# A change to a kernel

A Trainium2 kernel in raw Bass. Each change is traced through the code before it is run; then its result is given, and at the end why.

## The inputs

From the reference program:

~~~python
D_MODEL = 1024
BATCH = 1
SEQ = 512
DEPTH = 2
CHUNK = 64
Q_BLOCK = 128
N_MIXERS = 3
D_FF = 2816
EPS = 1e-6
A_HEADS = 8
A_KV_HEADS = 2
A_GROUP = A_HEADS // A_KV_HEADS
A_HEAD_DIM = 128
IDX_HEADS = 8
IDX_DIM = 64
TOPK_MAX = 256
A_SIZES = (A_HEADS * A_HEAD_DIM, A_KV_HEADS * A_HEAD_DIM, A_KV_HEADS * A_HEAD_DIM, IDX_HEADS * IDX_DIM, IDX_DIM, IDX_HEADS)
B_HEADS = 8
B_HEAD_DIM = 128
B_SIZES = (B_HEADS * B_HEAD_DIM, B_HEADS * B_HEAD_DIM, B_HEADS * B_HEAD_DIM, B_HEADS, B_HEADS * B_HEAD_DIM)
C_HEADS = 4
C_KEY_DIM = D_MODEL // 2
C_VAL_DIM = D_MODEL
C_HK = C_KEY_DIM // C_HEADS
C_HV = C_VAL_DIM // C_HEADS
C_GATE_RANK = 16
C_GATE_TAU = 16.0
C_SIZES = (C_KEY_DIM, C_KEY_DIM, C_VAL_DIM, C_VAL_DIM, C_GATE_RANK)
N_A = len(range(0, DEPTH, N_MIXERS))
N_B = len(range(1, DEPTH, N_MIXERS))
N_C = len(range(2, DEPTH, N_MIXERS))
kernel_name = "hybrid_dsa_fox_gla_macaron_adaln"
_drawn_inputs = setup_inputs
def setup_inputs(seed: int = 0) -> dict:
    key = jax.random.key(seed)
    ks = jax.random.split(key, 24)
    nrm = lambda k, shape, s: jax.random.normal(k, shape, jnp.float32) * s
    D = D_MODEL
    return {
        "x": nrm(ks[0], (BATCH, SEQ, D), 1.0),
        "c": nrm(ks[1], (BATCH, D), 1.0),
        "mod_w": nrm(ks[2], (DEPTH, D, 9 * D), 0.5 * D ** -0.5),
        "mod_b": nrm(ks[3], (DEPTH, 9 * D), 0.02),
        "ffn1_w_gu": nrm(ks[4], (DEPTH, D, 2 * D_FF), D ** -0.5),
        "ffn1_w_down": nrm(ks[5], (DEPTH, D_FF, D), D_FF ** -0.5),
        "ffn2_w_gu": nrm(ks[6], (DEPTH, D, 2 * D_FF), D ** -0.5),
        "ffn2_w_down": nrm(ks[7], (DEPTH, D_FF, D), D_FF ** -0.5),
        "post_gain": 1.0 + nrm(ks[8], (DEPTH, D), 0.02),
        "dsa_w_in": nrm(ks[9], (N_A, D, sum(A_SIZES)), D ** -0.5),
        "dsa_q_gain": 1.0 + nrm(ks[10], (N_A, A_HEAD_DIM), 0.02),
        "dsa_k_gain": 1.0 + nrm(ks[11], (N_A, A_HEAD_DIM), 0.02),
        "dsa_w_out": nrm(ks[12], (N_A, A_HEADS * A_HEAD_DIM, D), (A_HEADS * A_HEAD_DIM) ** -0.5),
        "fox_w_in": nrm(ks[13], (N_B, D, sum(B_SIZES)), D ** -0.5),
        "fox_f_bias": jax.random.uniform(ks[14], (N_B, B_HEADS), jnp.float32, 1.0, 4.0),
        "fox_q_gain": 1.0 + nrm(ks[15], (N_B, B_HEAD_DIM), 0.02),
        "fox_k_gain": 1.0 + nrm(ks[16], (N_B, B_HEAD_DIM), 0.02),
        "fox_w_out": nrm(ks[17], (N_B, B_HEADS * B_HEAD_DIM, D), (B_HEADS * B_HEAD_DIM) ** -0.5),
        "gla_w_in": nrm(ks[18], (N_C, D, sum(C_SIZES)), D ** -0.5),
        "gla_w_gate_up": nrm(ks[19], (N_C, C_GATE_RANK, C_KEY_DIM), C_GATE_RANK ** -0.5),
        "gla_b_gate": nrm(ks[20], (N_C, C_KEY_DIM), 0.1),
        "gla_o_gain": 1.0 + nrm(ks[21], (N_C, C_HV), 0.02),
        "gla_w_out": nrm(ks[22], (N_C, C_VAL_DIM, D), C_VAL_DIM ** -0.5),
    }
def setup_inputs(seed=0):
    import zlib
    import numpy as np
    out = dict(_drawn_inputs(seed))
    spreads = {}
    factors = {'dsa_q_gain': 8.0, 'dsa_k_gain': 8.0, 'fox_q_gain': 21.596, 'fox_k_gain': 8.0}
    for name, (base, spread) in spreads.items():
        noise = np.random.default_rng([zlib.crc32(name.encode()), seed]).standard_normal(out[name].shape)
        drawn = base * np.exp(spread * noise) if base else spread * noise
        out[name] = __import__('jax').numpy.asarray(drawn.astype(out[name].dtype))
    for name, factor in factors.items():
        out[name] = (out[name] * factor).astype(out[name].dtype)
    return out
~~~

## The kernel

This version passes the check below. Parts that the changes do not touch are left out, as marked.

~~~python
from contextlib import ExitStack
import concourse.bass as bass
from concourse import mybir
from concourse.alu_op_type import AluOpType as ALU
F32 = mybir.dt.float32
F32R = mybir.dt.float32r
BF16 = mybir.dt.bfloat16
ACT = mybir.ActivationFunctionType
P = 128
D = 1024
SEQ = 512
KT = D // P
NB = SEQ // P
D_FF = 2816
FF_TILES = D_FF // P
THIRDS = [(0, 8), (8, 8), (16, FF_TILES - 16)]
EPS = 1e-6
HEADS = 8
# ... lines 19 to 24 left out
EARLY = 6
# ... lines 26 to 29 left out
RING = 4
# ... lines 31 to 38 left out
KEYS = 1280
# ... lines 40 to 50 left out
AHEAD_ST = [1, 1, 2, 2, 3, 3, 5, 5, 6, 6]
AHEAD_OF = [range(0, 4), range(4, 6), range(6, 10), range(0)]
FFN_TILES = [MOD_FIRST, MOD_FIRST + 48, MOD_FIRST + 96, 2 * MOD_COLS]
def third_units(f, t):
    base = FFN_BASE[f] + sum(2 * THIRDS[u][1] + KT for u in range(t))
    return base, base + 2 * THIRDS[t][1]
HALF = SEQ // 2
WHOLE = KT // 2
LAST_DOWN = third_units(3, 2)[1]
def up_tiles(f, t, pair):
# ... lines 61 to 63 left out
    first = FFN_TILES[f] + per_third * t + 2 * pair
    return range(first, first + 2)
def down_tiles(f, t, d):
    if f >= 2 or t == 2:
# ... lines 68 to 73 stand in the diff
    return 3 * min(J, HEADS) + NB * max(J - HEADS, 0)
def build(nc, xt, cvec, columns, mod_t, w_units, out):
    ctx = ExitStack()
    with ctx:
        def sb(name, shape, dt=F32):
            return ctx.enter_context(nc.sbuf_tensor(name, shape, dt))
        def sem(name):
            return ctx.enter_context(nc.semaphore(name))
        wraw = sb("wraw", [P, RING, KT, P])
        whi = sb("whi", [P, RING, KT, P], F32R)
        wlo = sb("wlo", [P, RING, KT, P], F32R)
        xT = sb("xT", [P, KT, SEQ])
        h_hi = sb("h_hi", [P, KT, SEQ], F32R)
        h_lo = sb("h_lo", [P, KT, SEQ], F32R)
        hid_hi = sb("hid_hi", [P, KT, SEQ], F32R)
        hid_lo = sb("hid_lo", [P, KT, SEQ], F32R)
        mod_tile = sb("mod_tile", [P, D])
        cond = sb("cond", [P, D])
        act_tmp = sb("act_tmp", [P, 2, SEQ])
        dve_tmp = sb("dve_tmp", [P, 2, SEQ])
        sq = sb("sq", [P, 2, SEQ])
        ssum = sb("ssum", [P, SEQ])
# ... lines 96 to 114 left out
        rowsum = sb("rowsum", [P, 4, NB])
        rowinv = sb("rowinv", [P, 4, NB])
# ... lines 117 to 127 stand in the diff
            return arena[:, at:at + n]
        mod_slot = [piece(D * n, D) for n in range(6)] + [mod_tile[:, :], act_tmp.rearrange("p a n -> p (a n)")]
        ring_slot = [mod_tile[:, :]] + [piece(n * D, D) for n in (2, 3, 4)]
# ... lines 131 to 154 left out
        fox_qk = piece(0, 2 * SEQ).rearrange("p (t n) -> p t n", t=2)
        fox_vT = piece(1024, SEQ)
        fox_sig = piece(1536, 2 * SEQ).rearrange("p (t n) -> p t n", t=2)
        fox_nb = piece(2560, 2 * SEQ).rearrange("p (t n) -> p t n", t=2)
# ... lines 159 to 164 stand in the diff
            return ap.rearrange("q (p b) -> q b p", b=NB)
        low = [ctx.enter_context(nc.psum_tensor(f"bank{i}", [P, SEQ], F32)) for i in range(4)]
        middle = ctx.enter_context(nc.psum_tensor("bank45", [P, 2, SEQ], F32))
        high = [ctx.enter_context(nc.psum_tensor(f"bank{i}", [P, SEQ], F32)) for i in (6, 7)]
        bank = [b[:, :] for b in low] + [middle[:, n, :] for n in range(2)] + [b[:, :] for b in high]
# ... lines 170 to 175 left out
        FOX_S_BANK, FOX_VB, FOX_OUT = (4, 5, 6, 2), 3, (0, 1, 4, 3, 0, 1, 4, 3)
# ... lines 177 to 184 left out
        raw_in = [sem(f"raw_in{s}") for s in range(RING)]
        hi_ready, lo_ready, unit_done, evicted = sem("hi_ready"), sem("lo_ready"), sem("unit_done"), sem("evicted")
# ... lines 187 to 196 left out
        normed, h_rounded, h_ready = sem("normed"), sem("h_rounded"), sem("h_ready")
        act_out, hid_rounded, hid_ready = sem("act_out"), sem("hid_rounded"), sem("hid_ready")
# ... lines 199 to 204 left out
        shift_summed = sem("shift_summed")
        linked = sem("linked")
        iq_rounded, ik_rounded, ik_split = sem("iq_rounded"), sem("ik_rounded"), sem("ik_split")
        iw_ready = sem("iw_ready")
        ik_spread, iw_turned, dots_done, relu_ready, relu_used = (
            sem("ik_spread"), sem("iw_turned"), sem("dots_done"), sem("relu_ready"), sem("relu_used"))
        qk_sq, qk_stat, k_ready = sem("qk_sq"), sem("qk_stat"), sem("k_ready")
        root_out, root_in, cum_out = sem("root_out"), sem("root_in"), sem("cum_out")
        nb_in = [sem("nb_in0"), sem("nb_in1")]
        v_turned, v_rounded, v_ready = sem("v_turned"), sem("v_rounded"), sem("v_ready")
        q_rounded, q_split, qk_normed, qk_rounded = sem("q_rounded"), sem("q_split"), sem("qk_normed"), sem("qk_rounded")
        s_done, masked, negmax_ready, exp_done, p_ready = (
            sem("s_done"), sem("masked"), sem("negmax_ready"), sem("exp_done"), sem("p_ready"))
        p_turned, pt_rounded, pt_ready = sem("p_turned"), sem("pt_rounded"), sem("pt_ready")
        inverted, pv_done, gated = sem("inverted"), sem("pv_done"), sem("gated")
        fox_turned, fox_rounded, fox_split = sem("fox_turned"), sem("fox_rounded"), sem("fox_split")
        fz_ready, ls_ready, cum_ready = sem("fz_ready"), sem("ls_ready"), sem("cum_ready")
# ... lines 222 to 227 stand in the diff
        def ahead_first(a):
# ... lines 229 to 238 left out
        def tokens(h):
            return slice(0, SEQ) if h is None else slice(h * HALF, (h + 1) * HALF)
        def adds(d, h):
            return 7 * (SUMS_BEFORE[7] - 1) + d + (3 if h else 0)
        @block.sync
# ... lines 244 to 250 stand in the diff
                    sp.wait_ge(mod_done, t - MOD_SLOTS + 1)
                sp.dma_start(tile_slot(t), mod_t[first_tile(t), :, :]).then_inc(first_in[t % MOD_SLOTS], 16)
            def load_ahead(a):
                sp.dma_start(ahead[a % 2], w_units[AHEAD_UNITS[a], :, :]).then_inc(ahead_in[a % 2], 16)
            for k in range(KT):
                sp.dma_start(xT[:, k, :], xt[k, :, :]).then_inc(x_in[k], 16)
# ... lines 257 to 266 left out
            for f in range(4):
                for t, (f0, k) in enumerate(THIRDS):
                    up, down = third_units(f, t)
# ... lines 270 to 288 left out
            for h in range(2):
                for d in range(0, KT, 1 + h):
                    sp.wait_ge(posted, KT * (h + 1) + d + 1)
                    sp.dma_start(out[d, :, h * HALF:(h + 1) * HALF], xT[:, d, h * HALF:(h + 1) * HALF]).then_inc(stored, 16)
            sp.wait_ge(stored, 32 * KT)
        @block.gpsimd
        def _(pool):
# ... lines 296 to 303 left out
                               pattern=[[-1, P]], channel_multiplier=1).then_inc(const_ready, 1)
# ... lines 305 to 315 stand in the diff
                pool.tensor_tensor(wlo[:, s, :, :], wraw[:, s, :, :], whi[:, s, :, :].bitcast(F32), ALU.subtract)\
                    .then_inc(lo_ready, 1)
            for k in range(KT):
# ... lines 319 to 322 left out
                pool.tensor_tensor(h_lo[:, k, :], sq[:, k % 2, :], h_hi[:, k, :].bitcast(F32), ALU.subtract)\
# ... lines 324 to 330 stand in the diff
            def lo(n):
                pool.wait_ge(hi_ready, n + 1)
                pool.wait_ge(lo_ready, n)
                pool.tensor_tensor(wlo[:, n % RING, :, :], wraw[:, n % RING, :, :],
# ... lines 335 to 341 stand in the diff
            pool.wait_ge(root_out, 16)
# ... lines 343 to 345 left out
            for j in range(HEADS):
                if j == 3:
                    for g in range(KV_HEADS):
                        pool.wait_ge(qk_rounded, g + 1)
# ... lines 350 to 361 stand in the diff
                pool.wait_ge(inverted, j + 1)
                pool.wait_ge(p_ready, NB)
# ... lines 364 to 385 stand in the diff
                pool.wait_ge(root_out, 16 * (j + 2))
# ... lines 387 to 389 left out
                if j == 0:
                    pool.wait_ge(cum_ready, 1)
                    pool.dma_start(cum_rows[:, :], cum[0:HEADS, :]).then_inc(cum_out, 16)
                    pool.wait_ge(cum_out, 16)
# ... lines 394 to 400 stand in the diff
        ROOTS_BEFORE = list(range(8))
        LAST_UNIT = {st: down + KT + 3 for st, down in (
            (1, third_units(0, 2)[1]), (2, DSA_BASE + 17), (3, third_units(1, 2)[1]), (5, third_units(2, 2)[1]),
            (6, FOX_BASE + 33), (7, third_units(3, 2)[1]))}
        @block.scalar
        def _(act):
            def hi(s, i=0):
                if s >= UNITS:
# ... lines 409 to 416 stand in the diff
                    act.wait_ge(first_added, k - 2)
                act.activation(ssum[:, :] if k == 0 else sq[:, k % 2, :], xT[:, k, :], ACT.Square).then_inc(sq_ready, 1)
            def square(st, d):
                if d == 0:
                    act.wait_ge(stat_done, SUMS_BEFORE[st])
                    act.activation(ssum[:, :], xT[:, 0, :], ACT.Square).then_inc(sq_ready, 1)
                else:
                    if d >= 3:
                        act.wait_ge(ssum_added, 7 * (SUMS_BEFORE[st] - 1) + d - 2)
                    act.activation(sq[:, d % 2, :], xT[:, d, :], ACT.Square).then_inc(sq_ready, 1)
            def round_h(st, s):
                v, sh, _ = modulation(st)
                for k in range(KT):
                    if k == 1:
                        act.wait_ge(normed, KT * v + 2)
                        act.activation(ssum[:, :], bank[RB], ACT.Copy).then_inc(rb_kept, 1)
# ... lines 433 to 443 left out
            def first_h(k):
                act.wait_ge(normed, k + 1)
                if k >= 2:
                    act.wait_ge(h_ready, k - 1)
# ... lines 448 to 450 left out
                act.activation(h_hi[:, k, :], sq[:, k % 2, :], ACT.Copy).then_inc(h_rounded, 1)
            def ffn(f, st):
                for t, (f0, k) in enumerate(THIRDS):
                    up, down = third_units(f, t)
                    gate_first = t == 2
                    def up_body(up, i, h0, early=False):
                        for q in range(2):
                            s = up + 2 * q
                            if early and q == 0:
                                act.wait_ge(evicted, s + 1)
                                act.activation(act_tmp[:, 0, :], sq[:, 0, :], ACT.Silu, bias=shift_at(FFN_ST[f], 0),
                                               scale=1.0).then_inc(act_out, 1)
                                act.wait_ge(early_gated, f)
# ... lines 464 to 470 stand in the diff
                            if gate_first:
# ... lines 472 to 483 stand in the diff
                            up_body(up + 4, i, 2)
                    else:
                        with act.Fori(0, k // 2) as i:
                            up_body(up, i, 0)
# ... lines 488 to 493 left out
            def gain_square(d):
                if d >= 3:
                    act.wait_ge(gsum_added, d - 2)
                dst = gain_sum if d == 0 else gain_sq[:, d % 2, :]
                act.activation(dst, xT[:, d, :], ACT.Square, scale=gains[:, d:d + 1]).then_inc(gsq_ready, 1)
# ... lines 499 to 524 left out
            def down_stats(down, st):
                if st not in NORM:
                    last_stats(down)
                    return
                for d in range(KT):
                    act.wait_ge(evicted, down + d + 1)
                    square(st, d)
                    if st == 3:
                        gain_square(d)
                    v, _, column = modulation(st)
                    if d == 0:
                        act.wait_ge(shift_ready, v)
                    act.activation(h_hi[:, d, :], xT[:, d, :], ACT.Copy, scale=column[:, d:d + 1])\
                        .then_inc(early_rounded, 1)
                    hi(down + d + 4)
# ... lines 540 to 725 left out
        def _(dve):
# ... lines 727 to 729 left out
                ins.then_inc(linked, 1)
                dve.wait_ge(linked, links[0])
# ... lines 732 to 740 stand in the diff
                    dve.wait_ge(first_in[t % MOD_SLOTS], 16 * (t // MOD_SLOTS + 1))
# ... lines 742 to 744 left out
                src = tile_slot(t)
# ... lines 746 to 749 left out
            def add_sq(st, d):
                if 1 <= d:
# ... lines 752 to 754 left out
                    dve.tensor_tensor(ssum[:, :], ssum[:, :], sq[:, d % 2, :], ALU.add).then_inc(ssum_added, 1)
# ... lines 756 to 774 left out
            def last_roots(h):
# ... lines 776 to 778 left out
                dve.tensor_scalar(v, bank[OB][:, at], 1.0 / D, EPS, ALU.mult, ALU.add).then_inc(var_ready, 1)
# ... lines 780 to 786 left out
                dve.tensor_tensor(root[:, 0, 1, at], y, root[:, 0, 0, at].bitcast(F32), ALU.subtract)\
                    .then_inc(root_ready, 1)
# ... lines 789 to 795 stand in the diff
                    at = tokens(h)
# ... lines 797 to 799 left out
                    dve.tensor_tensor(ssum[:, at], ssum[:, at], sq[:, d % 2, at], ALU.add).then_inc(ssum_added, 1)
# ... lines 801 to 841 left out
            def prepare(st):
                v, base, _ = modulation(st)
# ... lines 844 to 849 left out
            def shift_sum(a):
                _, base, _ = modulation(AHEAD_ST[a])
                src = ahead[a % 2].rearrange("p (k n) -> p k n", k=KT)
# ... lines 853 to 857 left out
            def early_lower(st, d):
                v, _, column = modulation(st)
# ... lines 860 to 880 left out
            def norm(st, s, take_early, late=False):
# ... lines 882 to 912 left out
                dve.wait_ge(h_ready, KT * (v + 1))
            def make_gate(layer, which):
                base = MOD_COLS * layer + 3 * KT * which + 2 * KT
# ... lines 916 to 922 stand in the diff
                                         op0=ALU.mult, op1=ALU.add).then_inc(evicted, 1)
            def add_gain(d):
                if d >= 1:
# ... lines 926 to 928 left out
                    dve.tensor_tensor(gain_sum, gain_sum, gain_sq[:, d % 2, :], ALU.add).then_inc(gsum_added, 1)
            def down_stats(down, st, g):
                for d in range(KT):
                    add_x(down + d, d, 0, g, OUT_BANK[st][d] if st in OUT_BANK else None)
                    if d == 0:
                        prepare(st)
                    add_sq(st, d - 1)
                    if st == 3:
                        add_gain(d - 1)
                    if 1 <= d < KT - 1:
                        lo(down + d + 3)
                        early_lower(st, d - 1)
                add_sq(st, KT - 1)
                if st == 3:
                    add_gain(KT - 1)
                early_lower(st, KT - 2)
                early_lower(st, KT - 1)
# ... lines 946 to 948 left out
            def ffn(f, st):
                for t, (f0, k) in enumerate(THIRDS):
                    up, down = third_units(f, t)
                    tile0 = HID_BASE[("ffn", f)] + f0
# ... lines 953 to 958 stand in the diff
                            dve.scalar_tensor_tensor(out=dve_tmp[:, 0, :], in0=sq[:, 1, :], scalar=shift_at(FFN_ST[f], 1),
                                                     in1=act_tmp[:, 0, :], op0=ALU.add, op1=ALU.mult)\
                                .then_inc(early_gated, 1)
# ... lines 962 to 973 stand in the diff
                            for a in AHEAD_OF[f]:
# ... lines 975 to 986 left out
                        make_gate(f // 2, 2 * (f % 2))
# ... lines 988 to 994 stand in the diff
                        last_down(down, gate)
                    else:
                        down_stats(down, st, gate)
# ... lines 998 to 1282 left out
        def _(pe):
# ... lines 1284 to 1287 left out
            def with_lo(dst, s, k, lo_, last):
                return pe.matmul(dst, whi[:, s % RING, k, :], lo_, start=False, stop=last)
            def keep_warm(n):
# ... lines 1291 to 1297 stand in the diff
                    if ready is not None:
                        pe.wait_ge(hid_rounded, ready + k + 1)
                    with_hi(dst, s, k, A_hi[:, k, :], k == 0)
                    if ready is not None:
                        pe.wait_ge(hid_ready, ready + k + 1)
                    ins = with_lo(dst, s, k, A_lo[:, k, :], k == K - 1)
                ins.then_inc(unit_done, 1)
            def begin(s, free):
                pe.wait_ge(lo_ready, s + 1)
                pe.wait_ge(evicted, free)
            def section(s, dst, k0, k1, A_hi, A_lo, hid=None, v=None):
                for k in range(k0, k1):
                    if v is not None:
                        pe.wait_ge(h_ready, KT * v + k + 1)
                    if hid is not None:
                        pe.wait_ge(hid_rounded, hid + k + 1)
                    with_hi(dst, s, k, A_hi[:, k, :], k == 0)
                    if hid is not None:
                        pe.wait_ge(hid_ready, hid + k + 1)
                    ins = with_lo(dst, s, k, A_lo[:, k, :], k == KT - 1)
# ... lines 1318 to 1324 stand in the diff
                    if v is not None:
                        pe.wait_ge(h_rounded, KT * v + k + 1)
                    for q in range(2):
                        with_hi(bank[banks[q]][:, :], s + q, k, h_hi[:, k, :], k == 0)
                    if v is not None:
                        pe.wait_ge(h_ready, KT * v + k + 1)
# ... lines 1331 to 1336 stand in the diff
                        column = root[:, j % 2, part, at + b:at + b + 1].broadcast_to([P, P])
                        ins = pe.matmul(dst[:, b * P:(b + 1) * P], column, ident_r[:, :], start=(part == 0),
# ... lines 1339 to 1354 left out
            def shift_columns(st):
                first = AHEAD_ST.index(st)
                n = 2 if st == 3 else 4
                pe.wait_ge(shift_summed, first + n)
                for u in range(n):
                    pe.matmul(bank[SHIFT_BANK][:, u:u + 1], wsum[:, u, :], ones[:, 0:1], start=(u == 0), stop=True,
                              skip_group_check=True)
# ... lines 1362 to 1389 left out
            def ffn(f, st=None):
                v = NORM[st][0] if f else None
                for t, (f0, k) in enumerate(THIRDS):
                    up, down = third_units(f, t)
                    def up_body(up, i, first):
                        for q in range(2):
                            s = up + 2 * q
                            if first and q == 0:
# ... lines 1398 to 1404 stand in the diff
                            up_body(up, 0, True)
                        with pe.Fori(0, k // 2 - 1) as i:
                            up_body(up + 4, i, False)
                    else:
                        with pe.Fori(0, k // 2) as i:
                            up_body(up, i, False)
                    tile0 = HID_BASE[("ffn", f)] + f0
                    def down_body(i, q0, n):
# ... lines 1413 to 1419 stand in the diff
                        last_down(down, k, tile0)
                    else:
                        down_body(0, 0, KT)
            def last_down(down, K, tile0):
# ... lines 1424 to 1433 left out
                def last_spread(h):
# ... lines 1435 to 1439 left out
                                            start=(part == 0), stop=(part == 1))
# ... lines 1441 to 1447 stand in the diff
                            pe.wait_ge(hid_rounded, tile0 + k + 1)
                        with_hi(bank[s % 4][:, at], s, k, hid_hi[:, k, at], k == 0)
                        if d == 0:
                            pe.wait_ge(hid_ready, tile0 + k + 1)
# ... lines 1452 to 1454 left out
                    ins.then_inc(unit_done, 1)
# ... lines 1456 to 1494 left out
            def first_units():
# ... lines 1496 to 1504 left out
                for k in range(KT):
                    last = part(0, k)
# ... lines 1507 to 1679 left out
            def fox_score(j):
                pe.wait_ge(k_ready, 4 + 2 * j)
                pe.wait_ge(scaled, NB * j)
                for b in range(NB):
                    w = (b + 1) * P
                    dst = bank[FOX_S_BANK[b]]
# ... lines 1686 to 1738 left out
HID_BASE = {("ffn", 0): 0, "dsa": 22, ("ffn", 1): 30, ("ffn", 2): 52, "fox": 74, ("ffn", 3): 82}
# ... lines 1740 to 1792 left out
~~~

## The check

Each version is built for the chip and then run in the instruction-level simulator with its race detector on. The run must end, and the outputs must be finite and agree with the reference within bounds. A version can fail by a data race, a semaphore race, a deadlock, NaN or inf, wrong values, a read of memory that it has not written, or a refusal by the build. The simulator fills memory that was never written with NaN and refuses most reads of bytes that still belong to an earlier tile. The race detector takes semaphore waits and drains, with what follows from them, as order. Queue order serves between TensorE's matmuls and transposes, except in the row-tile case below; on another engine it does not order a compute instruction's write after an earlier compute instruction's read, whatever the distance. It also counts as data races, when nothing orders them, two engines on one PSUM bank and 32-partition quadrant, reads included; two matmuls from different row tiles of one tiling mode into one bank and quadrant; and two Pool instructions in which different Q7 cores both read or both write the same 16 partitions, the cores being counted from each operand's start partition. A wait on an engine's compute instruction covers its earlier compute instructions. Most reads of SBUF or PSUM bytes last written under another tensor's name are refused, padding included.

## Change 1, to the kernel above

~~~diff
--- before.py
+++ after.py
@@ -68,6 +68,33 @@
         return range(0)
     first = FFN_TILES[f] + 24 * t + 16 + d
     return range(first, first + 1)
+SUM_FFN = (3,)
+PLAIN_PAIRS = 4
+SUM_PAIRS = [third_units(f, t)[0] + 2 * n for f in SUM_FFN for t in range(3)
+             for n in range(0 if t else PLAIN_PAIRS, THIRDS[t][1])]
+PRODUCTS = 7
+def job(s):
+    return s + (PRODUCTS - 2) * sum(a < s for a in SUM_PAIRS)
+def summed(s):
+    return s in SUM_PAIRS or s - 1 in SUM_PAIRS
+def part_of(s, p):
+    return (third_start(s) + p // 2) % RING, 4 * (p % 2)
+def third_start(s):
+    return max(third_units(f, t)[0] for f in range(4) for t in range(3) if third_units(f, t)[0] <= s)
+def split_free(s):
+    if not summed(s - RING):
+        return job(s - RING) + 1
+    last = max(a for a in SUM_PAIRS if a < s)
+    return job(last) + min(2 * (s - last - 2) + 2, PRODUCTS)
+def part_free(s, p):
+    if s - 2 in SUM_PAIRS:
+        return job(s - 2) + p + 1
+    return job(s - RING + p // 2) + 1
+def raw_free(s):
+    a = s - RING
+    if not summed(a):
+        return job(a) + 1
+    return job(a) + PRODUCTS - 1 if a in SUM_PAIRS else job(a - 1) + PRODUCTS
 def dot_at(m):
     return m % 3 + 1, 2 * (m // 6) + m % 2
 def turned_before(J):
@@ -117,11 +144,14 @@
         iw = sb("iw", [P, NB * 8])
         top8 = sb("top8", [P, 8])
         deviation = sb("deviation", [P, NB])
-        qk = sb("qk", [P, 4, SEQ], F32R)
-        pt_hi = sb("pt_hi", [P, KEYS], F32R)
-        pt_lo = sb("pt_lo", [P, KEYS], F32R)
-        v_hi = sb("v_hi", [P, 2, NB, P], F32R)
-        v_lo = sb("v_lo", [P, 2, NB, P], F32R)
+        mix = sb("mix", [P, 4 * SEQ + 2 * KEYS + 4 * NB * P], F32R)
+        def mixed(at, n):
+            return mix[:, at:at + n]
+        qk = mixed(0, 4 * SEQ).rearrange("p (t n) -> p t n", t=4)
+        pt_hi, pt_lo = mixed(4 * SEQ, KEYS), mixed(4 * SEQ + KEYS, KEYS)
+        v_hi, v_lo = (mixed(4 * SEQ + 2 * KEYS + n * 2 * NB * P, 2 * NB * P)
+                      .rearrange("p (g b n) -> p g b n", g=2, b=NB) for n in range(2))
+        t_hi, t_lo = ([mixed(D * (3 * n + m), D).rearrange("p (k n) -> p k n", k=4) for m in range(3)] for n in range(2))
         ARENA = 6400
         arena = sb("arena", [P, ARENA])
         def piece(at, n):
@@ -159,6 +189,30 @@
         fox_S = [piece(3584, KEYS), piece(4864, KEYS)]
         cum = piece(4864, SEQ)
         fox_kb, dsa_kb = sq[:, 1, :], pt_lo[:, 0:KV_HEADS * SEQ].bitcast(F32)
+        hsum = piece(0, KT * SEQ).rearrange("p (k n) -> p k n", k=KT)
+        wcomb = piece(KT * SEQ, 4 * SEQ).rearrange("p (w k n) -> p w k n", w=4, k=4)
+        x_keep = (sq[:, 0, 0:HALF], piece(KT * SEQ + 4 * SEQ, HALF))
+        u2, u3, z_keep = sq[:, 0, HALF:SEQ], sq[:, 1, 0:HALF], sq[:, 1, HALF:SEQ]
+        ups = ssum[:, :]
+        first, second = slice(0, HALF), slice(HALF, SEQ)
+        low_k, high_k = slice(0, 4), slice(4, KT)
+        T_SUMS = ((hsum[:, low_k, first], t_hi[0], t_lo[0]), (hsum[:, low_k, second], t_hi[2], t_lo[2]),
+                  (hsum[:, high_k, second], t_hi[1], t_lo[1]),
+                  (hsum[:, high_k, first], h_hi[:, low_k, second], h_lo[:, low_k, second]))
+        MOVING = ((h_hi[:, low_k, first], h_lo[:, low_k, first]), (t_hi[1], t_lo[1]), (t_hi[0], t_lo[0]),
+                  (h_hi[:, high_k, first], h_lo[:, high_k, first]), (t_hi[2], t_lo[2]),
+                  (h_hi[:, high_k, second], h_lo[:, high_k, second]),
+                  (h_hi[:, low_k, second], h_lo[:, low_k, second]))
+        MOVING_SUM = (0, 3, 1, 0, 2, 0, 4)
+        def weight_part(s, p):
+            if p in (0, 3):
+                return wraw[:, s % RING, 4 * (p // 3):4 * (p // 3) + 4, :]
+            if p == 6:
+                return wraw[:, (s + 1) % RING, high_k, :]
+            return wcomb[:, (0, 1, 0, 0, 2, 3)[p], :, :]
+        def split_part(tile, s, p):
+            ring, k = part_of(s, p)
+            return tile[:, ring, k:k + 4, :]
         def by_block(ap):
             return ap.rearrange("q (b p) -> q b p", b=NB)
         def from_row(ap):
@@ -222,6 +276,9 @@
         scaled = sem("scaled")
         gsq_ready, gsum_added = sem("gsq_ready"), sem("gsum_added")
         stored, deviation_ready = sem("stored"), sem("deviation_ready")
+        h_summed, t_summed, t_rounded, t_split = sem("h_summed"), sem("t_summed"), sem("t_rounded"), sem("t_split")
+        w_combined, x_kept, z_kept = sem("w_combined"), sem("x_kept"), sem("z_kept")
+        u2_ready, u3_ready, c12_ready, ups_ready = sem("u2_ready"), sem("u3_ready"), sem("c12_ready"), sem("ups_ready")
         k_roots = nc.dram_tensor("k_roots", (HEADS + KV_HEADS, SEQ), F32).ap()
         cum_rows = nc.dram_tensor("cum_rows", (HEADS, SEQ), F32).ap()
         block = ctx.enter_context(nc.Block())
@@ -244,7 +301,7 @@
         def _(sp):
             def load(s, k=KT):
                 if s >= RING:
-                    sp.wait_ge(lo_ready, s - RING + 1)
+                    sp.wait_ge(lo_ready, raw_free(s))
                 sp.dma_start(wraw[:, s % RING, 0:k, :], w_units[s, :, 0:k * P].rearrange("p (k n) -> p k n", k=k)).then_inc(raw_in[s % RING], 16)
             def first_mod(t):
                 if t >= MOD_SLOTS:
@@ -305,11 +362,11 @@
             def fetch(t):
                 pool.wait_ge(mod_done, max(t - MOD_RING + 1, MOD_FIRST))
                 pool.dma_start(tile_slot(t), mod_t[t, :, :]).then_inc(ring_in[t % MOD_RING], 16)
-            def job(j, n, at=0):
+            def root_job(j, n, at=0):
                 pool.wait_ge(var_ready, j + 1)
                 pool.tensor_tensor(rstd[:, j % 2, at:at + n], var[:, j % 2, at:at + n], minus_half[:, 0:n], ALU.pow)\
                     .then_inc(rstd_ready, 1)
-            job(0, 4)
+            root_job(0, 4)
             def first_lo(s):
                 pool.wait_ge(hi_ready, s + 1)
                 pool.wait_ge(lo_ready, s)
@@ -324,7 +381,7 @@
                     .then_inc(h_ready, 1)
             for t in range(FFN_TILES[0], FFN_TILES[1]):
                 fetch(t)
-            job(1, 4)
+            root_job(1, 4)
             pool.wait_ge(evicted, DSA_BASE + 1)
             pool.dma_start(ikd[64:128, :], ikx[0:64, :]).then_inc(ik_spread, 16)
             pool.dma_start(act_tmp[0:8, 0, :], ikx[64:72, :]).then_inc(ik_spread, 16)
@@ -335,7 +392,7 @@
                                    whi[:, n % RING, :, :].bitcast(F32), ALU.subtract).then_inc(lo_ready, 1)
             for n in range(8, 12):
                 lo(DSA_BASE + n)
-            job(2, 8)
+            root_job(2, 8)
             pool.wait_ge(rstd_ready, 3)
             pool.dma_start(k_roots[HEADS:HEADS + KV_HEADS, :].rearrange("g (p b) -> p g b", b=NB),
                            rstd[:, 0, 0:KV_HEADS * NB].rearrange("p (g b) -> p g b", g=KV_HEADS)).then_inc(root_out, 16)
@@ -350,12 +407,12 @@
                         pool.tensor_tensor(qk[:, 2 + g, :], dsa_k[:, g, :], qk[:, g, :].bitcast(F32), ALU.subtract)\
                             .then_inc(k_ready, 1)
                 if j == HEADS - 1:
-                    job(4, NB * (HEADS - EARLY), NB * EARLY)
+                    root_job(4, NB * (HEADS - EARLY), NB * EARLY)
                 pool.wait_ge(q_rounded, j + 1)
                 pool.tensor_tensor(hid_lo[:, j, :], act_tmp[:, j % 2, :], hid_hi[:, j, :].bitcast(F32), ALU.subtract)\
                     .then_inc(q_split, 1)
                 if j == EARLY:
-                    job(3, NB * EARLY)
+                    root_job(3, NB * EARLY)
                 lo(DSA_BASE + 12 + j)
             for j in range(1, HEADS):
                 slot = j % len(dsa_S)
@@ -364,22 +421,22 @@
                 for b in range(NB):
                     sb_ = dsa_S[slot][:, BOFF[b]:BOFF[b] + (b + 1) * P]
                     pool.tensor_scalar(sb_, sb_, rowinv[:, slot, b:b + 1], None, ALU.mult).then_inc(p_ready, 1)
-            job(5, 4)
+            root_job(5, 4)
             for t in range(FFN_TILES[1], FFN_TILES[2]):
                 if t == FFN_TILES[1]:
                     pool.wait_ge(p_turned, turned_before(HEADS))
                 fetch(t)
-            job(6, 4)
-            job(7, 4)
+            root_job(6, 4)
+            root_job(7, 4)
             for t in range(FFN_TILES[2], FFN_TILES[3]):
                 fetch(t)
-            job(8, 4)
+            root_job(8, 4)
             def fetch_bias(j):
                 if j > 1:
                     pool.wait_ge(masked, NB * (HEADS + j - 1))
                 pool.dma_start(fox_nb[:, j % 2, :], cum_rows[j:j + 1, :].broadcast_to([P, SEQ])).then_inc(nb_in[j % 2], 16)
             for j in range(HEADS):
-                job(9 + j, 8)
+                root_job(9 + j, 8)
                 pool.wait_ge(rstd_ready, 10 + j)
                 pool.dma_start(k_roots[j, :].rearrange("(p b) -> p b", b=NB), rstd[:, (9 + j) % 2, NB:2 * NB])\
                     .then_inc(root_out, 16)
@@ -394,7 +451,51 @@
                     fetch_bias(0)
                 if j + 1 < HEADS:
                     fetch_bias(j + 1)
-            job(17, 4)
+            root_job(17, 4)
+            def sum_h():
+                for k in range(KT):
+                    pool.wait_ge(h_ready, KT * 5 + k + 1)
+                    pool.tensor_tensor(hsum[:, k, :], h_hi[:, k, :].bitcast(F32), h_lo[:, k, :].bitcast(F32), ALU.add)\
+                        .then_inc(h_summed, 1)
+            def combine_h(n):
+                h11, h12 = hsum[:, low_k, first], hsum[:, low_k, second]
+                h21, h22 = hsum[:, high_k, first], hsum[:, high_k, second]
+                dst, a, b = ((h11, h12, h11), (h12, h22, h12), (h22, h22, h11), (h21, h21, h22))[n]
+                pool.tensor_tensor(dst, a, b, ALU.subtract).then_inc(t_summed, 1)
+            def combine_w(s, w):
+                n = SUM_PAIRS.index(s)
+                if n:
+                    pool.wait_ge(lo_ready, job(SUM_PAIRS[n - 1]) + (3, 2, 5, 6)[w])
+                g, u = s % RING, (s + 1) % RING
+                a11, a12, a21, a22 = wraw[:, g, low_k, :], wraw[:, g, high_k, :], wraw[:, u, low_k, :], wraw[:, u, high_k, :]
+                if w == 0:
+                    pool.wait_ge(raw_in[g], 16 * (s // RING + 1))
+                    pool.wait_ge(raw_in[u], 16 * ((s + 1) // RING + 1))
+                    pool.tensor_tensor(wcomb[:, 0, :, :], a21, a22, ALU.add).then_inc(w_combined, 1)
+                elif w == 1:
+                    pool.wait_ge(w_combined, 4 * n + 1)
+                    pool.tensor_tensor(wcomb[:, 1, :, :], wcomb[:, 0, :, :], a11, ALU.subtract).then_inc(w_combined, 1)
+                elif w == 2:
+                    pool.tensor_tensor(wcomb[:, 2, :, :], a11, a21, ALU.subtract).then_inc(w_combined, 1)
+                else:
+                    pool.wait_ge(w_combined, 4 * n + 2)
+                    pool.tensor_tensor(wcomb[:, 3, :, :], a12, wcomb[:, 1, :, :], ALU.subtract).then_inc(w_combined, 1)
+            sum_h()
+            s0 = SUM_PAIRS[0]
+            pool.wait_ge(h_summed, KT)
+            combine_h(0)
+            combine_w(s0, 0)
+            combine_h(1)
+            pool.wait_ge(t_summed, 2)
+            combine_h(2)
+            combine_w(s0, 1)
+            pool.wait_ge(t_summed, 3)
+            combine_h(3)
+            combine_w(s0, 2)
+            combine_w(s0, 3)
+            for s in SUM_PAIRS[1:]:
+                for w in range(4):
+                    combine_w(s, w)
         NORM_JOB = [0, 1, 5, 6, 7, 8, 17, 18]
         SUMS_BEFORE = [0, 1, 2, 3, 3, 4, 5, 6]
         POST_RB = 4
@@ -409,8 +510,51 @@
                     return
                 act.wait_ge(raw_in[s % RING], 16 * (s // RING + 1) + 16 * i)
                 if s >= RING:
-                    act.wait_ge(unit_done, s - RING + 1 + RING * i)
+                    act.wait_ge(unit_done, split_free(s) + RING * i)
                 act.activation(whi[:, s % RING, :, :], wraw[:, s % RING, :, :], ACT.Copy).then_inc(hi_ready, 1)
+            def part_hi(s, p):
+                n = SUM_PAIRS.index(s)
+                if p in (0, 3):
+                    act.wait_ge(raw_in[s % RING], 16 * (s // RING + 1))
+                elif p == 6:
+                    act.wait_ge(raw_in[(s + 1) % RING], 16 * ((s + 1) // RING + 1))
+                else:
+                    act.wait_ge(w_combined, 4 * n + (0, 2, 1, 0, 3, 4)[p])
+                act.wait_ge(unit_done, part_free(s, p))
+                act.activation(split_part(whi, s, p), weight_part(s, p), ACT.Copy).then_inc(hi_ready, 1)
+            def next_hi(s, p):
+                if s + 2 in SUM_PAIRS:
+                    part_hi(s + 2, p)
+                elif p in (1, 3, 5, 6):
+                    hi(s + 2 + (1, 3, 5, 6).index(p))
+            def round_t(m):
+                if m == 3:
+                    act.wait_ge(unit_done, job(SUM_PAIRS[0]))
+                src, dst, _ = T_SUMS[m]
+                act.wait_ge(t_summed, m + 1)
+                act.activation(dst, src, ACT.Copy).then_inc(t_rounded, 1)
+            def sum_pair(s, tile):
+                n, j, q = SUM_PAIRS.index(s), job(s), tile % 2
+                xy, z = bank[s % 4], bank[(s + 1) % 4]
+                act.wait_ge(unit_done, j + 1)
+                act.wait_ge(evicted, s - 2)
+                act.activation(x_keep[q], xy[:, first], ACT.Copy).then_inc(x_kept, 1)
+                next_hi(s, 0)
+                next_hi(s, 1)
+                act.wait_ge(unit_done, j + 3)
+                act.wait_ge(evicted, s)
+                act.activation(z_keep, z[:, first], ACT.Copy).then_inc(z_kept, 1)
+                next_hi(s, 2)
+                act.wait_ge(unit_done, j + 4)
+                act.activation(act_tmp[:, q, first], xy[:, first], ACT.Silu)
+                next_hi(s, 3)
+                next_hi(s, 4)
+                act.wait_ge(c12_ready, n + 1)
+                act.activation(act_tmp[:, q, second], act_tmp[:, q, second], ACT.Silu).then_inc(act_out, 1)
+                next_hi(s, 5)
+                next_hi(s, 6)
+                act.wait_ge(evicted, s + 2)
+                act.activation(hid_hi[:, tile, :], dve_tmp[:, q, :], ACT.Copy).then_inc(hid_rounded, 1)
             def first_square(k):
                 act.wait_ge(x_in[k], 16)
                 if k >= 3:
@@ -464,7 +608,7 @@
                                 act.activation(hid_hi[:, bass.ds(h0, 1), :], dve_tmp[:, 0:1, :], ACT.Copy)\
                                     .then_inc(hid_rounded, 1)
                                 continue
-                            act.wait_ge(unit_done, s + 2 + 4 * i)
+                            act.wait_ge(unit_done, job(s) + 2 + 4 * i)
                             if s >= 4:
                                 act.wait_ge(evicted, s - 2 + 4 * i)
                             act.activation(act_tmp[:, q, :], bank[s % 4][:, :], ACT.Silu).then_inc(act_out, 1)
@@ -472,12 +616,33 @@
                                 act.wait_ge(evicted, s + 2 + 4 * i)
                                 act.activation(hid_hi[:, bass.ds(i * 2 + h0 + q, 1), :], dve_tmp[:, q:q + 1, :],
                                                ACT.Copy).then_inc(hid_rounded, 1)
-                            hi(s + 4, i)
-                            hi(s + 5, i)
+                            if s + 4 in SUM_PAIRS:
+                                into = s + 4 if s + 2 not in SUM_PAIRS else s + 2
+                                for p in range(4) if into == s + 4 else range(4, PRODUCTS):
+                                    part_hi(into, p)
+                            else:
+                                hi(s + 4, i)
+                                hi(s + 5, i)
                             if not gate_first:
                                 act.wait_ge(evicted, s + 2 + 4 * i)
                                 act.activation(hid_hi[:, bass.ds(i * 2 + h0 + q, 1), :], dve_tmp[:, q:q + 1, :],
                                                ACT.Copy).then_inc(hid_rounded, 1)
+                    if f in SUM_FFN:
+                        if t == 0:
+                            up_body(up, 0, 0, True)
+                            up_body(up + 4, 0, 2)
+                            for m in range(4):
+                                round_t(m)
+                        for tile in range(0 if t else PLAIN_PAIRS, k):
+                            sum_pair(up + 2 * tile, tile)
+                        if t < 2:
+                            for q in range(4):
+                                hi(down + q + 4)
+                            for p in range(PRODUCTS):
+                                part_hi(down + KT, p)
+                        else:
+                            down_stats(down, st)
+                        continue
                     if t == 0:
                         up_body(up, 0, 0, f > 0)
                         with act.Fori(0, k // 2 - 1) as i:
@@ -732,9 +897,50 @@
             def lo(s, i=0):
                 if s >= UNITS:
                     return
-                dve.wait_ge(hi_ready, s + 1 + RING * i)
+                dve.wait_ge(hi_ready, job(s) + 1 + RING * i)
                 dve.tensor_tensor(wlo[:, s % RING, :, :], wraw[:, s % RING, :, :], whi[:, s % RING, :, :].bitcast(F32),
                                   ALU.subtract).then_inc(lo_ready, 1)
+            def part_lo(s, p):
+                dve.wait_ge(hi_ready, job(s) + p + 1)
+                hi_ = split_part(whi, s, p)
+                dve.tensor_tensor(split_part(wlo, s, p), weight_part(s, p), hi_.bitcast(F32), ALU.subtract)\
+                    .then_inc(lo_ready, 1)
+            def next_lo(s, p):
+                if s + 2 in SUM_PAIRS:
+                    part_lo(s + 2, p)
+                elif p in (1, 3, 5, 6):
+                    lo(s + 2 + (1, 3, 5, 6).index(p))
+            def split_t(m):
+                src, hi_, dst = T_SUMS[m]
+                dve.wait_ge(t_rounded, m + 1)
+                dve.tensor_tensor(dst, src, hi_.bitcast(F32), ALU.subtract).then_inc(t_split, 1)
+            def sum_pair(s, tile, outs, rounded):
+                n, j, q = SUM_PAIRS.index(s), job(s), tile % 2
+                xy, z = bank[s % 4], bank[(s + 1) % 4]
+                next_lo(s, 0)
+                dve.wait_ge(x_kept, n + 1)
+                dve.wait_ge(unit_done, j + 2)
+                dve.tensor_tensor(u2, xy[:, second], x_keep[q], ALU.add).then_inc(u2_ready, 1)
+                for p in (1, 2, 3):
+                    next_lo(s, p)
+                dve.wait_ge(unit_done, j + 5)
+                dve.tensor_tensor(u3, xy[:, second], x_keep[q], ALU.add).then_inc(u3_ready, 1)
+                dve.wait_ge(z_kept, n + 1)
+                dve.wait_ge(u3_ready, n + 1)
+                dve.tensor_tensor(ups[:, second], u3, z_keep, ALU.add).then_inc(ups_ready, 1)
+                next_lo(s, 4)
+                dve.wait_ge(unit_done, j + 6)
+                dve.tensor_tensor(act_tmp[:, q, second], z[:, first], u2, ALU.add).then_inc(c12_ready, 1)
+                next_lo(s, 5)
+                dve.wait_ge(unit_done, j + 7)
+                dve.tensor_tensor(ups[:, first], xy[:, second], x_keep[q], ALU.add).then_inc(ups_ready, 1)
+                dve.wait_ge(act_out, outs)
+                dve.wait_ge(ups_ready, 2 * n + 2)
+                dve.tensor_tensor(dve_tmp[:, q, :], act_tmp[:, q, :], ups, ALU.mult).then_inc(evicted, 2)
+                next_lo(s, 6)
+                dve.wait_ge(hid_rounded, rounded)
+                dve.tensor_tensor(hid_lo[:, tile, :], dve_tmp[:, q, :], hid_hi[:, tile, :].bitcast(F32), ALU.subtract)\
+                    .then_inc(hid_ready, 1)
             def mod_column(t):
                 if t < MOD_FIRST:
                     col = first_tile(t)
@@ -789,7 +995,7 @@
             def last_down(down, g):
                 def add_last(n, d, h):
                     at = tokens(h)
-                    dve.wait_ge(unit_done, down + n + 1)
+                    dve.wait_ge(unit_done, job(down) + n + 1)
                     dve.scalar_tensor_tensor(out=xT[:, d, at], in0=bank[(down + d) % 4][:, at], scalar=g[:, d:d + 1],
                                              in1=xT[:, d, at], op0=ALU.mult, op1=ALU.add).then_inc(evicted, 1)
                 def sum_square(n, d, h):
@@ -916,7 +1122,7 @@
                 dve.wait_ge(mod_done, base + KT)
                 link(dve.tensor_scalar(gate[:, :], modc[:, base:base + KT], 0.5, None, ALU.mult))
             def add_x(s, d, i, g, at=None):
-                dve.wait_ge(unit_done, s + 1 + 4 * i)
+                dve.wait_ge(unit_done, job(s) + 1 + 4 * i)
                 at = s % 4 if at is None else at
                 dve.scalar_tensor_tensor(out=xT[:, bass.ds(i * 4 + d, 1), :], in0=bank[at].unsqueeze(1),
                                          scalar=g[:, bass.ds(i * 4 + d, 1)], in1=xT[:, bass.ds(i * 4 + d, 1), :],
@@ -953,6 +1159,9 @@
                     pair0 = PAIR_BASE[f] + f0
                     for n in range(k):
                         s, q = up + 2 * n, n % 2
+                        if s in SUM_PAIRS:
+                            sum_pair(s, n, pair0 + n + 1, tile0 + n + 1)
+                            continue
                         dve.wait_ge(act_out, pair0 + n + 1)
                         if f and t == n == 0:
                             dve.wait_ge(evicted, s + 2)
@@ -962,12 +1171,19 @@
                         else:
                             dve.tensor_tensor(dve_tmp[:, q, :], act_tmp[:, q, :], bank[(s + 1) % 4][:, :], ALU.mult)\
                                 .then_inc(evicted, 2)
-                            if t < 2:
+                            if s + 4 in SUM_PAIRS:
+                                into = s + 4 if s + 2 not in SUM_PAIRS else s + 2
+                                for p in range(4) if into == s + 4 else range(4, PRODUCTS):
+                                    part_lo(into, p)
+                            elif t < 2:
                                 lo(s + 4)
                                 lo(s + 5)
                         dve.wait_ge(hid_rounded, tile0 + n + 1)
                         dve.tensor_tensor(hid_lo[:, n, :], dve_tmp[:, q, :], hid_hi[:, n, :].bitcast(F32),
                                           ALU.subtract).then_inc(hid_ready, 1)
+                        if s + 2 in SUM_PAIRS:
+                            for m in range(4):
+                                split_t(m)
                         if t == 2:
                             lo(s + 4)
                             lo(s + 5)
@@ -988,7 +1204,11 @@
                     if t < 2:
                         for d in range(KT):
                             add_x(down + d, d, 0, gate)
-                            lo(down + d + 4)
+                            if d < 4 or f not in SUM_FFN:
+                                lo(down + d + 4)
+                            else:
+                                for p in range(2 * d - 8, min(2 * d - 6, PRODUCTS)):
+                                    part_lo(down + KT, p)
                             for m in down_tiles(f, t, d):
                                 mod_column(m)
                     elif f == 3:
@@ -1291,7 +1511,7 @@
                 for _ in range(n):
                     pe.matmul(bank[MODB][:, :], ident_r[:, :], hid_hi[:, 0, :], start=True, stop=True)
             def unit(s, i, dst, K, A_hi, A_lo, free, ready=None):
-                pe.wait_ge(lo_ready, s + 1 + RING * i)
+                pe.wait_ge(lo_ready, job(s) + 1 + RING * i)
                 if free > 0 or not isinstance(i, int):
                     pe.wait_ge(evicted, free + RING * i)
                 for k in range(K):
@@ -1318,7 +1538,7 @@
                 if k1 == KT:
                     ins.then_inc(unit_done, 1)
             def pair(s, i, banks, free, v=None):
-                pe.wait_ge(lo_ready, s + 2 + RING * i)
+                pe.wait_ge(lo_ready, job(s) + 2 + RING * i)
                 if s > 2 or not isinstance(i, int):
                     pe.wait_ge(evicted, free + RING * i)
                 for k in range(KT):
@@ -1331,6 +1551,29 @@
                     for q in range(2):
                         ins = with_lo(bank[banks[q]][:, :], s + q, k, h_lo[:, k, :], k == KT - 1)
                 ins.then_inc(unit_done, 2)
+            def sum_pair(s):
+                n, j = SUM_PAIRS.index(s), job(s)
+                x, y, z = bank[s % 4][:, first], bank[s % 4][:, second], bank[(s + 1) % 4][:, first]
+                pe.wait_ge(evicted, s - 2)
+                for p, dst in enumerate((x, y, z, x, y, z, y)):
+                    if p == 3:
+                        pe.wait_ge(x_kept, n + 1)
+                    if p == 4:
+                        pe.wait_ge(u2_ready, n + 1)
+                    if p == 5:
+                        pe.wait_ge(z_kept, n + 1)
+                    if p == 6:
+                        pe.wait_ge(u3_ready, n + 1)
+                    if n == 0 and MOVING_SUM[p]:
+                        pe.wait_ge(t_split, MOVING_SUM[p])
+                    pe.wait_ge(lo_ready, j + p + 1)
+                    w_hi, w_lo = split_part(whi, s, p), split_part(wlo, s, p)
+                    for k in range(4):
+                        m_hi, m_lo = (m[:, k, :] for m in MOVING[p])
+                        pe.matmul(dst, w_hi[:, k, :], m_hi, start=p in (0, 2) and k == 0, stop=False, skip_group_check=True)
+                        pe.matmul(dst, w_lo[:, k, :], m_hi, start=False, stop=False, skip_group_check=True)
+                        ins = pe.matmul(dst, w_hi[:, k, :], m_lo, start=False, stop=k == 3, skip_group_check=True)
+                    ins.then_inc(unit_done, 1)
             def spread(dst, j, at):
                 for b in range(NB):
                     for part in range(2):
@@ -1398,7 +1641,13 @@
                                 early(s, st)
                             else:
                                 pair(s, i, (s % 4, (s + 1) % 4), s - 2, v if first else None)
-                    if t == 0:
+                    if f in SUM_FFN:
+                        if t == 0:
+                            up_body(up, 0, True)
+                            up_body(up + 4, 0, False)
+                        for tile in range(0 if t else PLAIN_PAIRS, k):
+                            sum_pair(up + 2 * tile)
+                    elif t == 0:
                         if f == 0:
                             first_units()
                         else:
@@ -1413,7 +1662,9 @@
                         for q in range(q0, n):
                             s = down + q
                             unit(s, i, bank[s % 4][:, :], k, hid_hi, hid_lo, s - 3, tile0 if q == 0 else None)
-                    if t < 2:
+                    if t < 2 and f in SUM_FFN:
+                        down_body(0, 0, KT)
+                    elif t < 2:
                         with pe.Fori(0, 2) as i:
                             down_body(i, 0, 4)
                     elif f == 3:
@@ -1441,7 +1692,7 @@
                     ins.then_inc(rb_ready, 1)
                 for n, d, h in last_units():
                     s, at = down + d, tokens(h)
-                    pe.wait_ge(lo_ready, s + 1)
+                    pe.wait_ge(lo_ready, job(s) + 1)
                     pe.wait_ge(evicted, s + 1 if h else s - 3)
                     for k in range(K):
                         if d == 0:
~~~

### Trace

1. The hunks, in order.
- Index helpers: `SUM_PAIRS`, `job`, `part_of`, `split_free`, `part_free`, `raw_free`.
- `qk`, `pt_*`, `v_*` become views of one tensor `mix`; `t_hi`, `t_lo` alias them.
- New views `hsum`, `wcomb`, `x_keep` (arena, `sq`), `u2`, `u3`, `z_keep` (`sq`), `ups` (`ssum`); tables `T_SUMS`, `MOVING`.
- Eleven new semaphores.
- SP `load` waits `lo_ready` at `raw_free(s)`.
- Pool: `job` renamed `root_job`; new `sum_h`, `combine_h`, `combine_w`.
- ScalarE: `hi` waits `split_free(s)`; new `part_hi`, `round_t`, `sum_pair` reading `bank[s % 4]`, `bank[(s + 1) % 4]`; unrolled path for f = 3.
- VectorE: counts go through `job`; new `part_lo`, `split_t`, `sum_pair`.
- TensorE: counts go through `job`; new `sum_pair` with seven products into x, y, z.

2. Sizes. `mix` has 2048 + 2560 + 2048 = 6656 elements per partition, the sum of the five old tensors, so SBUF does not grow. `t_hi`/`t_lo` cover 0..6144, each 1024 elements as [P, 4, 256], which matches `hsum[:, low_k, first]`. In the arena `hsum` is 0..4096, `wcomb` 4096..6144 as [P, 4, 4, 128], `x_keep[1]` 6144..6400, and `ARENA = 6400`. All views end in bounds.

3. Names and operands. `t_hi[m]` is written by `round_t` and `t_lo[m]` by `split_t` under `mix` before TensorE passes `pe.wait_ge(t_split, MOVING_SUM[p])`. Pool operands (`h_hi`, `h_lo`, `hsum`, `wraw`, `wcomb`) are all SBUF. Each new VectorE instruction has at most one PSUM input (`xy[:, second]` or `z[:, first]`). Matmul outputs are 256 fp32 columns inside one bank. No printed operand is illegal.

4. Counts. Let U be the first up unit of f = 3 (`FFN_BASE` is left out). `SUM_PAIRS` holds U+8, U+10, U+12, U+14, then 8 and 6 more, 18 in all. s0 = U+8, `job(s0)` = U+8, `job(U+10)` = U+15. On ScalarE, s = U+4 issues `part_hi(U+8, 0..3)` and s = U+6 issues `part_hi(U+8, 4..6)`, so `hi_ready` runs from U+9 to U+15. `part_lo` waits `job(s) + p + 1`, the same values. `part_free(U+8, p)` is U+5, U+5, U+6, U+6, U+7, U+7, U+8, and the ring slot (U + p//2) % 4 is the slot of unit U+4+p//2. The counts agree.

5. Deadlock at entry? `part_hi(s0, 1)` needs `w_combined` ≥ 2. Pool reaches that after `h_ready` 41..48, `raw_in` of units U+8 and U+9, and its own `t_summed` ≥ 2. The loads need `lo_ready` ≥ U+5 and U+6, from plain units. None of these needs a later ScalarE step. `round_t(3)` waits `unit_done` ≥ U+8, given by the plain pair U+6, whose weights were split earlier. No cycle shows in the printed lines.

6. Pool `combine_h`, run by hand.
- After `pool.wait_ge(h_summed, KT)`, n = 0 computes h11 = h12 − h11. It reads `hsum[:, low_k, second]` and raises `t_summed` to 1.
- `combine_w(s0, 0)` has n = 0, so there is no `lo_ready` wait; it waits only on `raw_in[g]` and `raw_in[u]`.
- n = 1 computes h12 = h22 − h12, which writes `hsum[:, low_k, second]`.

Is that write ordered after the read in n = 0? The first wait on `t_summed` is `pool.wait_ge(t_summed, 2)`, which stands after `combine_h(1)`. The `raw_in` increments come from loads gated by `lo_ready` U+5 and U+6, raised by VectorE for plain units that never wait on `t_summed`. The check states that queue order outside TensorE does not order a write after an earlier read, whatever the distance. The pair is unordered on every schedule: a data race in SBUF.

7. The other Pool steps. n = 2 writes h22 (read by n = 1) and reads h11 (written by n = 0); `t_summed` ≥ 2 covers both. n = 3 reads h22 behind `t_summed` ≥ 3. `combine_w(s, 1)` reads `wcomb[:, 0]` behind `w_combined` ≥ 4n+1, and w = 3 reads `wcomb[:, 1]` behind 4n+2. For n = 1, w = 0 rewrites `wcomb[:, 0]` after `lo_ready` ≥ U+11, which is `part_lo(s0, 2)`. That follows `part_hi(s0, 1)`, which waited `w_combined` ≥ 2, so Pool's own earlier read is covered as well. These close.

8. PSUM bank `xy`, first summed pair, j = U+8.
- x and y are columns 0..255 and 256..511 of the same bank `s % 4`, all 128 partitions.
- TensorE p = 0 writes x and raises `unit_done` to j+1.
- ScalarE then runs `act.activation(x_keep[q], xy[:, first], ACT.Copy)`, behind `unit_done` ≥ j+1 and `evicted` ≥ s−2.
- TensorE p = 1 writes y behind `t_split` ≥ 3 and `lo_ready` ≥ j+2 only.

Does either wait follow `x_kept`? `split_t(2)` and `part_lo(s0, 1)` stand in the plain pairs, before VectorE's `sum_pair`, and depend on `round_t` and `part_hi`, which precede the copy on ScalarE. `pe.wait_ge(x_kept, n + 1)` comes only at p = 3. The copy does not wait for j+2 either. The Trainium skill, "PSUM — Partial Sum Buffer", says that two engines on one bank and quadrant collide even at disjoint columns, and the check counts this as a data race. The fault repeats: for s = U+10, `part_lo(U+10, 1)` is issued during the previous pair, and the last pair has the same shape.

9. More conflicts on the same banks. conflict aside, VectorE reads `xy[:, second]` for `u2` behind `unit_done` ≥ j+2, while TensorE p = 3 writes x behind `x_kept` and `lo_ready` ≥ j+4; `u2_ready` is awaited only at p = 4. ScalarE's Silu reads `xy[:, first]` behind j+4 while p = 4 writes y with no wait on it. For bank z, `z_kept` at p = 5 orders ScalarE's copy before the second write, and VectorE's read waits j+6, so that bank closes.

10. Accumulation flags. `start` is set at p = 0 and p = 2 only. The start at p = 0 clears the bits of the whole `xy` bank, so the first matmul of p = 1 overwrites y and the later ones add. p = 2 clears only the other bank. p = 3 adds to x, p = 4 and p = 6 add to y, p = 5 adds to z. The flags give defined sums and no stale data enters.

11. Other uses of `job`. Before s0, `job(s)` = s, `split_free(s)` = `raw_free(s)` = s−3, so f = 0..2 and both mixers keep their old waits. In the VectorE and TensorE `last_down` the printed waits are converted; further waits on these counters lie in left-out lines.

12. Weighing. The build shows no printed reason to refuse, and no deadlock precedes the new code. First in time is the Pool write-after-read on `hsum[:, low_k, second]` between `combine_h(0)` and `combine_h(1)` (step 6), unordered on every schedule. Next is the ScalarE read of x against the TensorE write of y in one bank (step 8), equally certain, then the conflicts of step 9. All are of one kind, so the run is expected to stop on a data race early in the last feed-forward block.

Verdict before the run: it fails with a data race (chance of passing: 3 in 100).

### Result

The version failed with a data race.

~~~text
PsumBankConflict: PSUM bank conflict (core 0): PE WRITE(bank2) and the earlier Activation READ(bank2) both use PSUM bank 2, partitions 0-31, and nothing orders them: the earlier instruction is Activation instruction #872 and engine PE is only synchronized with Activation instructions through #870.
Prior Instruction I-3717 : ACT Activation wait:S[evicted]>=276 out=[dt.float32@sq_set:[[1024, 128], [1, 256]]] in=[dt.float32@bank2_set:[[512, 128], [1, 256]], 0, 1, 0] func=ActivationFunctionType.Copy  update:S[x_kept]++1
Current Instruction I-14101 :  PE Matmult wait:S[lo_ready]>=280 out=[dt.float32@bank2_set+256:[[512, 128], [1, 256]]] in=[dt.float32r@mix_set+1024:[[6656, 128], [1, 256]], dt.float32r@whi_set+2560:[[4096, 128], [1, 128]]] start_tensor_calc=False stop_tensor_calc=False tile_size=(128, 128) tile_position=(0, 0) 
~~~

## Trying a fix

Step 8 found this fault: the `x_keep` copy (I-3717, #872, `evicted` 276, so s = j = 278) reads bank 2 while product p = 1 (I-14101, `lo_ready` 280) writes its y half; PE is ordered only through #870. Steps 9 and 6 are mended too.

~~~diff
--- before.py
+++ after.py
@@ -486,4 +486,5 @@
             combine_h(0)
             combine_w(s0, 0)
+            pool.wait_ge(t_summed, 1)
             combine_h(1)
             pool.wait_ge(t_summed, 2)
@@ -547,5 +548,5 @@
                 next_hi(s, 2)
                 act.wait_ge(unit_done, j + 4)
-                act.activation(act_tmp[:, q, first], xy[:, first], ACT.Silu)
+                act.activation(act_tmp[:, q, first], xy[:, first], ACT.Silu).then_inc(x_kept, 1)
                 next_hi(s, 3)
                 next_hi(s, 4)
@@ -919,5 +920,5 @@
                 xy, z = bank[s % 4], bank[(s + 1) % 4]
                 next_lo(s, 0)
-                dve.wait_ge(x_kept, n + 1)
+                dve.wait_ge(x_kept, 2 * n + 1)
                 dve.wait_ge(unit_done, j + 2)
                 dve.tensor_tensor(u2, xy[:, second], x_keep[q], ALU.add).then_inc(u2_ready, 1)
@@ -1557,8 +1558,10 @@
                 pe.wait_ge(evicted, s - 2)
                 for p, dst in enumerate((x, y, z, x, y, z, y)):
+                    if p == 1:
+                        pe.wait_ge(x_kept, 2 * n + 1)
                     if p == 3:
-                        pe.wait_ge(x_kept, n + 1)
+                        pe.wait_ge(u2_ready, n + 1)
                     if p == 4:
-                        pe.wait_ge(u2_ready, n + 1)
+                        pe.wait_ge(x_kept, 2 * n + 2)
                     if p == 5:
                         pe.wait_ge(z_kept, n + 1)
~~~

Each write to `xy` now follows the last read: p = 1 the copy, p = 3 `u2`, p = 4 the Silu, p = 6 `u3`. The Silu waits j+4, so its second `x_kept` increment comes after both waits for 2n+1. Each awaited read stands before the `next_hi` step needing that product, so no cycle appears. The Pool wait closes step 6. Left-out lines of the last down pass, with its counts and reuse of `ssum` and `sq`, remain the main risk. Chance of passing: 77 in 100.

The patched version passed the check.

The pass confirms, in the simulator only (not run on a chip), that the patched waits order the bank's accesses. They cure the fault and keep the shared bank and all seven products, but give up the overlap of products 1, 3 and 4 with the reads before them. The wait before `combine_h(1)` is order that the check did not ask for: the failing run had passed that pair unreported. No hunk was tested alone.

## Why change 1 failed

Step 8 has the cause right. The rule is in the check and the Trainium skill, "PSUM — Partial Sum Buffer": accesses by two engines to one bank and quadrant need an order even at disjoint columns. Before the change each gate and up product had a bank of its own; readers waited for the pair's `unit_done`, and reuse waited on `evicted`. By that page a chip raises `PSUM_COLLISION` and the reader can get wrong data when the accesses overlap (not run on a chip).

The trace in hindsight. Step 8 named the reported pair; its counts hold with U = 270. Step 12 ranked it second, behind step 6: "First in time is the Pool write-after-read". Step 6's "a data race in SBUF" is false for this check: product 1 waits, through `t_split` ≥ 3, for `t_summed` ≥ 3, so both Pool steps had run when the run stopped at the bank conflict. No semaphore ordered that pair. The conflicts of step 9 follow from the code and were not reached; the patched version orders them. Step 10 holds for it too, since x and y still share a bank. Step 11 rested on left-out lines; the pass settles them for the simulator.

To carry over. When several accumulators share one PSUM bank and 32-partition quadrant, check every ScalarE or VectorE access to one of them against the matmuls into all of them, and against the other engine's accesses: waits must order each two, whichever comes first. Separate banks or quadrants remove the conflict between different accumulators; accesses to the same accumulator still need their order.
